# A change to a kernel

A Trainium2 kernel in Tile. Each change is traced through the code before it is run; then its result is given, and at the end why.

## The inputs

From the reference program:

~~~python
D_MODEL = 1024
BATCH = 1
SEQ = 128
DEPTH = 2
DEC_BATCH = 1
DEC_SEQ = 512
PAST_LEN = 128
GRID_W = 64
N_HEADS = 16
HEAD_DIM = D_MODEL // N_HEADS
D_RNN = D_MODEL // 2
RNN_HEADS = 8
RNN_BLOCK = D_RNN // RNN_HEADS
CONV_W = 4
D_FOURIER = D_MODEL // 2
FOURIER_GROUPS = 4
FOURIER_CH = D_FOURIER // FOURIER_GROUPS
D_IN_EVEN = 2 * D_RNN + D_FOURIER
D_OUT_EVEN = D_RNN + D_FOURIER
D_FF = 4 * D_MODEL
NA_ROWS = 8
NA_COLS = 16
C_SCALE = 8.0
N_EVEN = (DEPTH + 1) // 2
N_ODD = DEPTH // 2
ALPHA = (2 * DEPTH) ** 0.25
BETA = (8 * DEPTH) ** -0.25
LN_EPS = 1e-5
kernel_name = "hybrid_diffusion_rglru_fnet_natten_step"
~~~

The reference program's inputs, by name, type and shape:

~~~text
x_prompt: float32 [1, 128, 1024]
x_sample: float32 [1, 512, 1024]
c: float32 [1, 1024]
state_lru: float32 [1, 1, 2, 512]
cache_k: float32 [1, 1, 16, 128, 64]
cache_v: float32 [1, 1, 16, 128, 64]
c_ctx: float32 [1024]
ada_w: float32 [2, 1024, 6144]
ada_b: float32 [2, 6144]
ln1_g: float32 [2, 1024]
ln1_b: float32 [2, 1024]
ln2_g: float32 [2, 1024]
ln2_b: float32 [2, 1024]
w1: float32 [2, 1024, 4096]
b1: float32 [2, 4096]
w2: float32 [2, 4096, 1024]
b2: float32 [2, 1024]
e_w_in: float32 [1, 1024, 1536]
e_b_in: float32 [1, 1536]
e_conv_w: float32 [1, 4, 512]
e_conv_b: float32 [1, 512]
e_w_r: float32 [1, 2, 8, 64, 64]
e_b_r: float32 [1, 2, 512]
e_w_i: float32 [1, 2, 8, 64, 64]
e_b_i: float32 [1, 2, 512]
e_lam: float32 [1, 2, 512]
e_w_out: float32 [1, 1024, 1024]
e_b_out: float32 [1, 1024]
o_w_qkv: float32 [1, 1024, 3072]
o_b_qkv: float32 [1, 3072]
o_rpb: float32 [1, 16, 15, 31]
o_w_out: float32 [1, 1024, 1024]
o_b_out: float32 [1, 1024]
~~~

## The kernel

This version passes the check below. Parts that the changes do not touch are left out, as marked.

~~~python
import math
from contextlib import ExitStack
import numpy as np
import concourse.bass as bass
import concourse.tile as tile
from concourse import mybir
F32 = mybir.dt.float32
F32R = mybir.dt.float32r
AF = mybir.ActivationFunctionType
OP = mybir.AluOpType
PSUM = bass.MemoryType.PSUM
DRAM = bass.MemoryType.DRAM
D = 1024
TS = 512
TP = 128
T = TS + TP
NT = 5
DR = 512
DFF = 4096
NFB = 4
H = 16
HD = 64
GA = 384
GB = T - GA
ALPHA = 4.0 ** 0.25
EPS = 1e-5
CSCALE = 8.0
MASKED = -1e30
LN_ACT = 2
TAIL_POS = 2
PUMP_POS = 0
HT_PRI = 0
LEAD = 3
GC = 3
ADA_FIN = 2
X_FIRST = 3
W_AT = (2, 0, 0)
W_BY = (3, 3, 3, 3)
ADA_MLP = 2
PLAIN = 6
EARLY_P = (0, 1)
EARLY = 4
LN_HI = "pool"
LN_LO = ("dve", "dve")
PC_C = 0
PC_BIN = 16
PC_CW = 24
PC_CB = 40
PC_BR = 44
PC_BI = 52
PC_LAM = 60
PC_ST = 68
PC_B1 = 76
PC_BQ = 140
PC_BK = 148
PC_ADA = 156
PC_N = 172
(V_BOUT, V_LN1G0, V_LN1B0, V_LN2G0, V_LN2B0, V_B20, V_BV, V_BO, V_LN1G1, V_LN1B1, V_LN2G1, V_LN2B1, V_B21,
 V_BFOUR) = range(14)
def stream_plan():
    u = []
    u += [("in", m) for m in range(4)]
    u += [("gate", 0)]
    u += [("four", k) for k in range(4)]
# ... lines 65 to 80 left out
class Slots:
    def __init__(self, pool, tag, n):
        self.pool, self.tag, self.count = pool, tag, 0
        self.free = list(range(n))
    def get(self, shape, dtype=F32, last=False):
        i = self.free.pop(-1 if last else 0)
        self.count += 1
        t = self.pool.tile(shape, dtype, name=f"{self.tag}{i}_{self.count}", tag=f"{self.tag}{i}", bufs=1)
        return Slot(self, i, t)
class Slot:
    def __init__(self, mgr, i, t):
        self.mgr, self.i, self.t = mgr, i, t
    def done(self):
        assert self.i is not None
        self.mgr.free.append(self.i)
        self.i = None
class Half:
    def __init__(self, slot, i, left):
        self.slot, self.t, self.left = slot, slot.t[:, i], left
    def done(self):
        self.left.pop()
        if not self.left:
            self.slot.done()
class Kern:
    AHEAD = 2
    def __init__(self, ctx, nc, tc, a):
        self.nc, self.tc, self.a = nc, tc, a
        sb = ctx.enter_context(tc.tile_pool(name="sb", bufs=1))
        ps = ctx.enter_context(tc.tile_pool(name="ps", bufs=1, space=PSUM))
        dr = ctx.enter_context(tc.tile_pool(name="dr", bufs=1, space=DRAM))
        self.sb = sb
        self.R = Slots(sb, "R", 6)
        self.raw = Slots(sb, "raw", 3)
        self.sp = Slots(sb, "sp", 4)
        self.vec = Slots(sb, "vec", 4)
        self.n = Slots(sb, "n", 6)
        self.acc = Slots(sb, "acc", 1)
        self.bank = Slots(ps, "bank", 8)
        self.small_i = 0
        self.gscr = dr.tile([2, 2, 2, D], F32, name="gscr")
        self.xscr = dr.tile([NT, 128, D], F32, name="xscr")
        self.xsum = [[dr.tile([128, 512], F32, name=f"xsum{t}_{n}") for n in range(2)] for t in range(NT)]
        self.plan = stream_plan()
        self.pos = 0
        self.dma_pos = 0
        self.split_pos = 0
        self.sub = 0
        self.raws = []
        self.ready = []
        self.seen = 0
        self.extra = []
        self.ada_every = 0
        self.ada_done = set()
    def small(self, shape, dtype=F32, bufs=4, tag="sm"):
        self.small_i += 1
        return self.sb.tile(shape, dtype, name=f"{tag}_{self.small_i}", tag=tag, bufs=bufs)
    def psum(self, shape=None):
        return self.bank.get(shape or [128, 512])
    @staticmethod
    def paired(key):
        return key[0] == "w1" and key[2] >= PLAIN
    def split_unit(self, s, src, cols):
        self.nc.scalar.activation(s.t[:, 0, :cols], src[:, :cols], AF.Copy)
        self.nc.vector.tensor_tensor(out=s.t[:, 1, :cols], in0=src[:, :cols],
                                     in1=s.t[:, 0, :cols].bitcast(F32), op=OP.subtract)
    def pump(self):
        while self.raws:
            key = self.plan[self.split_pos] if self.split_pos < len(self.plan) else None
            pair = self.paired(key)
            if len(self.ready) >= (3 if pair else self.AHEAD) or not (self.sp.free or self.extra):
                break
            if pair and self.sub == 0 and len(self.raws) < 2:
                break
            s = self.sp.get([128, 2, 1024], F32R) if self.sp.free else self.extra.pop(0)
            if pair:
                self.split_pair(s)
            else:
# ... lines 158 to 161 left out
                self.split_pos += 1
            self.ready.append(s)
            self.fetch()
        self.fetch()
    def split_pair(self, s):
        nc = self.nc
        r = self.raws
        if self.sub == 0:
            r0, r1 = r[0].t, r[1].t
            self.sums = [self.vec.get([128, 1024]) for _ in range(2)]
            s1, s2 = (self.sums[0].t[:, i * 512:(i + 1) * 512] for i in range(2))
            s3, s4 = (self.sums[1].t[:, i * 512:(i + 1) * 512] for i in range(2))
            self.split_unit(s, r0, 1024)
            nc.gpsimd.tensor_tensor(out=s1, in0=r1[:, :512], in1=r1[:, 512:], op=OP.add)
            nc.gpsimd.tensor_tensor(out=s2, in0=s1, in1=r0[:, :512], op=OP.subtract)
            nc.gpsimd.tensor_tensor(out=s3, in0=r0[:, :512], in1=r1[:, :512], op=OP.subtract)
            nc.gpsimd.tensor_tensor(out=s4, in0=r0[:, 512:], in1=s2, op=OP.subtract)
            r.pop(0).done()
        elif self.sub < 3:
            self.split_unit(s, self.sums[self.sub - 1].t, 1024)
            self.sums[self.sub - 1].done()
        else:
            self.split_unit(s, r[0].t[:, 512:], 512)
# ... lines 185 to 187 left out
    def next_sub(self):
        if not self.ready:
            self.pump()
        s = self.ready.pop(0)
        self.pump()
        return s
    def add_extra(self):
        if self.raws:
            r = self.R.get([128, 2, 2, 1024], F32R)
            left = [0, 0]
            self.extra = [Half(r, i, left) for i in range(2)]
            self.pump()
    def fetch(self, n=8):
        while self.raw.free and self.dma_pos < len(self.plan) and n > 0:
            n -= 1
            r = self.raw.get([128, 1024])
            cols = 384 if self.plan[self.dma_pos] == ("dft", 2) else 1024
            self.nc.sync.dma_start(out=r.t[:, :cols], in_=self.a["wts"][self.dma_pos][:, :cols])
            self.raws.append(r)
            self.dma_pos += 1
    def next(self, key):
        self.seen += 1
        for _ in range(self.ada_every):
            next(self.ada, None)
        assert self.plan[self.pos] == key, (self.plan[self.pos], key)
        self.pos += 1
        if not self.ready:
            self.pump()
        s = self.ready.pop(0)
        self.pump()
        return s
    def mm(self, out, lhsT, rhs, start, stop):
        self.nc.tensor.matmul(out, lhsT, rhs, start=start, stop=stop)
    def ws_steps(self, key, src, groups, nk=8):
        s = self.next(key)
        outs = [self.psum() for _ in groups]
        for k in range(nk):
            wh, wl = s.t[:, 0, k * 128:(k + 1) * 128], s.t[:, 1, k * 128:(k + 1) * 128]
            hi, lo = src(k)
            for (c0, c1), o in zip(groups, outs):
                self.mm(o.t[:, :c1 - c0], wh, hi[:, c0:c1], k == 0, False)
                self.mm(o.t[:, :c1 - c0], wh, lo[:, c0:c1], False, False)
            for (c0, c1), o in zip(groups, outs):
                self.mm(o.t[:, :c1 - c0], wl, hi[:, c0:c1], False, k == nk - 1)
            if k < nk - 1:
                yield None
        s.done()
        yield outs
    def ws(self, key, src, groups=((0, GA), (GA, T)), nk=8):
        for r in self.ws_steps(key, src, groups, nk):
            pass
        return r
    def ws_part(self, key, src, g, prev):
        s = self.next(key) if prev is None else prev[0]
        o = self.psum()
        v = o.t[:, :g[1] - g[0]]
        for k in range(8):
            wh, wl = s.t[:, 0, k * 128:(k + 1) * 128], s.t[:, 1, k * 128:(k + 1) * 128]
            hi, lo = src(k)
            self.mm(v, wh, hi[:, g[0]:g[1]], k == 0, False)
            self.mm(v, wh, lo[:, g[0]:g[1]], False, False)
            self.mm(v, wl, hi[:, g[0]:g[1]], False, k == 7)
        if prev is None:
            return s, o
        s.done()
        return [prev[1], o]
    def tok_mm(self, o, s, kk, k, src, t, start, stop):
        hi, lo = src(k)
        wh, wl = s.t[:, 0, kk * 512:(kk + 1) * 512], s.t[:, 1, kk * 512:(kk + 1) * 512]
        c = slice(t * 128, (t + 1) * 128)
        self.mm(o, hi[:, c], wh, start, False)
        self.mm(o, hi[:, c], wl, False, False)
        self.mm(o, lo[:, c], wh, False, stop)
    def tok_k_outer(self, keys, ks, src, tiles=range(NT)):
        outs = {}
        last = len(keys) - 1
        for i, key in enumerate(keys):
            s = self.next(key)
            for t in tiles:
                if i == 0:
                    outs[t] = self.psum()
                for kk in range(2):
                    self.tok_mm(outs[t].t, s, kk, ks[i] * 2 + kk, src, t, i == 0 and kk == 0,
                                i == last and kk == 1)
            s.done()
        return outs
    def units_all(self, keys):
        return [self.next(k) for k in keys]
    def load_vec(self, i, n=D):
        v = self.vec.get([128, 1024])
        src = self.a["vecs"]
        self.nc.sync.dma_start(out=v.t[:, :n], in_=bass.AP(tensor=src.tensor, offset=src.offset + i * D,
                                                           ap=[[0, 128], [1, n]]))
        return v
    def load_gates(self, l, which):
        g = []
        for cond in range(2):
            v = self.vec.get([128, 1024])
            self.nc.sync.dma_start(out=v.t[:, :D], in_=self.gscr[l, which, cond:cond + 1, :].to_broadcast([128, D]))
            g.append(v)
        return g
    def split_to(self, hi, lo, src, eng="act", lo_eng="dve"):
        if eng == "act":
            self.nc.scalar.activation(hi, src, AF.Copy)
        else:
            self.nc.gpsimd.tensor_scalar(hi, src, 1.0, 0.0, op0=OP.mult, op1=OP.add)
        (self.nc.vector if lo_eng == "dve" else self.nc.gpsimd).tensor_tensor(
            out=lo, in0=src, in1=hi.bitcast(F32), op=OP.subtract)
    def rstd(self, src, gran=512):
        nc = self.nc
        st = self.small([128, 2, 6], tag="bn", bufs=3)
        for i in range(2):
            nc.vector.bn_stats(st[:, i, :], src[:, i * 512:(i + 1) * 512])
        mv = self.small([128, 2], tag="mv", bufs=4)
        nc.vector.bn_aggr(mv, st)
        rs = self.small([128, 2], tag="rs", bufs=4)
        nc.vector.tensor_scalar(rs[:, 0:1], mv[:, 1:2], EPS, None, op0=OP.add)
        nc.gpsimd.tensor_tensor(out=rs[:, 1:2], in0=rs[:, 0:1], in1=self.mhalf, op=OP.pow)
        return mv[:, 0:1], rs[:, 1:2]
    def ada_setup(self):
        nc = self.nc
        s = self.small([128, 8, 32], tag="cx", bufs=2)
        nc.vector.memset(s, 0.0)
        nc.scalar.activation(s[:, :, 0:2], self.pack[:, PC_C:PC_C + 16].rearrange("p (k c) -> p k c", c=2), AF.Silu)
        self.s = s
        self.mod = [self.sb.tile([128, 4, 2, 8], F32, name=f"mod{l}", tag=f"mod{l}") for l in range(2)]
    def ada_load(self, l, g, k, half, dst):
        c0 = g * 2048 + half * 1024
        self.nc.sync.dma_start(out=dst, in_=self.a["ada_w"][l, k * 128:(k + 1) * 128, c0:c0 + 1024])
    def ada_mm(self, bank, k, half, w):
        for q in range(2):
            g = half * 2 + q
            self.mm(bank[g * 32:(g + 1) * 32, :], self.s[:, k, :], w[:, q * 512:(q + 1) * 512], k == 0, k == 7)
    def ada_finish(self, l, g, bank):
# ... lines 322 to 330 left out
        for part in range(2):
            g0 = 2 * part
            dst = {(0, 0): 0, (0, 1): 1, (1, 1): 2, (2, 0): 3}.get((g, part))
            if dst is None:
                which = 0 if g == 1 else 1
                for gg in range(2):
                    nc.gpsimd.dma_start(
                        out=self.gscr[l, which, :, gg * 512:(gg + 1) * 512],
                        in_=row[(g0 + gg) * 32:(g0 + gg) * 32 + 2, :])
# ... lines 340 to 343 left out
            v = tr.t.rearrange("p (j r) -> p r j", j=4)
            for cond in range(2):
                for gg in range(2):
                    nc.vector.tensor_scalar(self.mod[l][:, dst, cond, gg * 4:gg * 4 + 4],
                                            v[:, (g0 + gg) * 32 + cond, :], float(dst % 2), None, op0=OP.add)
            tr.done()
        ab.done()
    def ada_gen(self, groups):
# ... lines 352 to 354 left out
        def fill():
            nonlocal i
            while i < len(todo) and len(q) < 2:
                w = self.n.get([128, 1024], last=i >= 2)
                self.ada_load(*todo[i], w.t)
                q.append(w)
                i += 1
        fill()
        yield
        bank = fin = prev = None
        for l, g, k, half in todo:
# ... lines 366 to 371 left out
            if k == 7 and half == 1:
                fin = self.ada_finish(l, g, bank)
                next(fin)
            if half == 1:
                yield
                if k == ADA_FIN and fin is not None:
                    next(fin, None)
                    fin = None
                    self.ada_done.add(prev)
            if k == 7:
                prev = (l, g)
        if fin is not None:
            next(fin, None)
            self.ada_done.add(prev)
    def ada_sum_gen(self, l):
        nc = self.nc
        todo = [(p, k) for p in range(6) for k in range(8)]
        q = []
        i = 0
        def fill():
            nonlocal i
            while i < len(todo) and len(q) < 2:
                w = self.n.get([128, 1024], last=i >= 2)
                p, k = todo[i]
                nc.sync.dma_start(out=w.t, in_=self.a["ada_w"][l, k * 128:(k + 1) * 128, p * 1024:(p + 1) * 1024])
                q.append(w)
                i += 1
        fill()
        yield
        acc = fin = None
        for p, k in todo:
            if fin is not None:
                next(fin, None)
            w = q.pop(0)
            if k == 0:
                acc = self.acc.get([128, 2, 1024])
            f = [self.s[:, k, cond:cond + 1] for cond in range(2)]
            if k == 0:
                nc.vector.tensor_scalar(acc.t[:, 0, :], w.t, f[0], None, op0=OP.mult)
                nc.scalar.activation(acc.t[:, 1, :], w.t, AF.Copy, scale=f[1])
            else:
                nc.vector.scalar_tensor_tensor(acc.t[:, 0, :], w.t, f[0], acc.t[:, 0, :], op0=OP.mult, op1=OP.add)
                nc.scalar.activation(w.t, w.t, AF.Copy, scale=f[1])
                nc.gpsimd.tensor_tensor(out=acc.t[:, 1, :], in0=acc.t[:, 1, :], in1=w.t, op=OP.add)
            w.done()
            fill()
            if k == 7:
                fin = self.ada_sum_finish(l, p, acc)
            yield
        for _ in fin:
            yield
    def ada_sum_finish(self, l, p, acc):
        nc = self.nc
        ab = self.n.get([128, 1024])
        b = self.a["ada_b"]
        for cond in range(2):
            nc.sync.dma_start(out=ab.t[cond * 64:(cond + 1) * 64, :512], in_=bass.AP(
                tensor=b.tensor, offset=b.offset + l * 6144 + p * 1024, ap=[[512, 2], [0, 32], [1, 512]]))
        bank = self.psum()
        for cond in range(2):
            for hf in range(2):
                g = cond * 2 + hf
                self.mm(bank.t[g * 32:(g + 1) * 32, :], self.ones, acc.t[:, cond, hf * 512:(hf + 1) * 512], True, True)
        acc.done()
        row = ab.t[:, 512:1024]
        nc.vector.tensor_tensor(out=row, in0=bank.t, in1=ab.t[:, :512], op=OP.add)
        bank.done()
        yield
        dst = {0: 0, 1: 1, 3: 2, 4: 3}.get(p)
        if dst is None:
            for cond in range(2):
                for hf in range(2):
                    g = cond * 2 + hf
                    nc.gpsimd.dma_start(out=self.gscr[l, p // 3, cond:cond + 1, hf * 512:(hf + 1) * 512],
                                        in_=row[g * 32:g * 32 + 1, :])
        else:
# ... lines 448 to 450 left out
            v = tr.t.rearrange("p (j r) -> p r j", j=4)
            for cond in range(2):
                for hf in range(2):
                    nc.vector.tensor_scalar(self.mod[l][:, dst, cond, hf * 4:hf * 4 + 4],
                                            v[:, (cond * 2 + hf) * 32, :], float(dst % 2), None, op0=OP.add)
            tr.done()
        ab.done()
        if p == 5:
            self.ada_done |= {(l, 1), (l, 2)}
    def ada_flush(self, l):
        while not {(l, 1), (l, 2)} <= self.ada_done:
            next(self.ada, None)
    def evac_gated(self, o, x, t, n, gates, sums=None):
        nc = self.nc
        c = slice(n * 512, (n + 1) * 512)
        tmp = self.n.get([128, 1024])
        nc.vector.tensor_tensor(out=tmp.t[:, :512], in0=o.t, in1=gates[t // 4].t[:, c], op=OP.mult)
        o.done()
        if sums is None:
            nc.gpsimd.tensor_tensor(out=x[:, t, c], in0=x[:, t, c], in1=tmp.t[:, :512], op=OP.add)
        else:
            nc.vector.scalar_tensor_tensor(x[:, t, c], tmp.t[:, :512], 1.0, x[:, t, c], op0=OP.mult, op1=OP.add,
                                           accum_out=sums[:, n:n + 1])
        tmp.done()
    def make_base(self, x, gates, bias, tmp_done=None):
        nc = self.nc
        for cond in range(2):
            gb = self.n.get([128, 1024])
            nc.gpsimd.tensor_tensor(out=gb.t, in0=gates[cond].t[:, :D], in1=bias.t[:, :D], op=OP.mult)
            for t in (range(4) if cond == 0 else range(4, 5)):
                nc.vector.scalar_tensor_tensor(x[:, t, :], x[:, t, :], ALPHA, gb.t, op0=OP.mult, op1=OP.add)
            gb.done()
    def ln_var(self, src, m):
        nc = self.nc
        nc.scalar.activation(self.junk, src, AF.Square, bias=m[:, 2:3], accum_out=m[:, 4:5])
        nc.vector.tensor_scalar(m[:, 5:6], m[:, 4:5], 1.0 / D, EPS, op0=OP.mult, op1=OP.add)
        nc.gpsimd.tensor_tensor(out=m[:, 3:4], in0=m[:, 5:6], in1=self.mhalf, op=OP.pow)
    def ln_tail(self, x, t, m, gv, bv, keep):
        nc = self.nc
# ... lines 490 to 505 left out
    def ln_norm(self, src):
        nc = self.nc
        mu, rs = self.rstd(src)
        nb = self.small([128, 1], tag="nb", bufs=4)
        nc.vector.scalar_tensor_tensor(nb, mu, -1.0, rs, op0=OP.mult, op1=OP.mult)
        n = self.n.get([128, 1024])
        nc.scalar.activation(n.t, src, AF.Identity, bias=nb, scale=rs)
        return n
    def ln_to_hT(self, n, t, l, which, hT):
        with self.tc.high_priority(HT_PRI):
            self.ln_to_hT_(n, t, l, which, hT)
    def ln_to_hT_(self, n, t, l, which, hT):
        nc = self.nc
        cond = t // 4
# ... lines 520 to 541 left out
    def chunks(regs):
        return lambda k: (regs[k // 4].t[:, k % 4, 0, :], regs[k // 4].t[:, k % 4, 1, :])
    def start(self):
        nc, a = self.nc, self.a
        self.pack = self.sb.tile([128, PC_N], F32, name="pack", tag="pack")
        self.ident = self.sb.tile([128, 128], F32, name="ident", tag="ident")
        self.mhalf = self.sb.tile([128, 1], F32, name="mhalf", tag="mhalf")
        nc.vector.memset(self.mhalf, -0.5)
        self.ones = self.sb.tile([128, 32], F32, name="ones", tag="ones")
        nc.vector.memset(self.ones, 1.0)
        self.junk = self.sb.tile([128, D], mybir.dt.bfloat16, name="junk", tag="junk")
        self.sel = self.sb.tile([128, 4], F32, name="sel", tag="sel")
# ... lines 554 to 558 left out
        def load_x(t):
            nc.sync.dma_start(out=x.t[:, t, :], in_=a["x0"][t * 128:(t + 1) * 128, :])
        def load_q(q):
            for i in range(q * 4, q * 4 + 4):
                nc.sync.dma_start(out=ws[i], in_=a["ada0"][i])
# ... lines 564 to 624 left out
        hT = [self.R.get([128, 4, 2, T], F32R)]
        outs = [[self.psum(), self.psum()] for _ in range(3)]
        first = []
        def prod(i, c, h):
            wh = first[i].t[:, 0, c * 128:(c + 1) * 128]
            wl = first[i].t[:, 1, c * 128:(c + 1) * 128]
            for (c0, c1), o in zip(((0, GA), (GA, T)), outs[i]):
                v = o.t[:, :c1 - c0]
                self.mm(v, wh, h[:, 0, c0:c1], c == 0, False)
                self.mm(v, wh, h[:, 1, c0:c1], False, False)
            for (c0, c1), o in zip(((0, GA), (GA, T)), outs[i]):
                self.mm(o.t[:, :c1 - c0], wl, h[:, 0, c0:c1], False, c == 7)
# ... lines 637 to 667 left out
    def conv(self, outs, cc, xc, xhl):
        nc = self.nc
        p = self.pack
        xp = self.n.get([128, 1024])
        b = p[:, PC_BIN + cc:PC_BIN + cc + 1]
        for c0, c1 in ((0, 2), (514, 518), (646, 647)):
            nc.gpsimd.memset(xp.t[:, c0:c1], 0.0)
        nc.scalar.activation(xp.t[:, 2:2 + GA], outs[0].t[:, :GA], AF.Identity, bias=b)
        nc.scalar.activation(xp.t[:, 2 + GA:2 + TS], outs[1].t[:, :TS - GA], AF.Identity, bias=b)
        nc.scalar.activation(xp.t[:, 518:646], outs[1].t[:, TS - GA:GB], AF.Identity, bias=b)
        for o in outs:
            o.done()
        w = [p[:, PC_CW + cc * 4 + k:PC_CW + cc * 4 + k + 1] for k in range(4)]
        cb = p[:, PC_CB + cc:PC_CB + cc + 1]
        for o0, i0, n in ((0, 0, TS), (TS, 516, TP)):
            d = xc[:, o0:o0 + n]
            nc.vector.tensor_scalar(d, xp.t[:, i0:i0 + n], w[0], cb, op0=OP.mult, op1=OP.add)
            for k in range(1, 4):
                nc.vector.scalar_tensor_tensor(d, xp.t[:, i0 + k:i0 + k + n], w[k], d, op0=OP.mult, op1=OP.add)
        xp.done()
        self.split_to(xhl[:, 0, :], xhl[:, 1, :], xc)
# ... lines 689 to 708 left out
    def rg(self, hf, RI, A, XC):
        nc = self.nc
        js = [(d, c2, d * 2 + c2, d * 4 + hf * 2 + c2) for c2 in range(2) for d in range(2)]
        for d, c2, j, col in js:
            r = RI[:, j, 0, :]
            nc.gpsimd.tensor_tensor(out=RI[:, j, 1, :], in0=RI[:, j, 1, :], in1=XC[:, hf * 2 + c2, :], op=OP.mult)
            nc.scalar.activation(A[j], r, AF.Exp, scale=self.nsp8[:, col:col + 1])
            nc.scalar.activation(r, r, AF.Tanh, scale=self.sp8[:, col:col + 1])
            a2 = self.n.get([128, 1024])
            nc.scalar.activation(a2.t[:, :T], A[j], AF.Square)
            nc.vector.scalar_tensor_tensor(r, a2.t[:, :T], 1.0, r, op0=OP.add, op1=OP.mult)
            a2.done()
        for d, c2, j, col in js:
# ... lines 722 to 733 left out
            fin = T - 1 if d == 0 else TS
            nc.gpsimd.tensor_copy(self.newst[:, col:col + 1], h[:, fin:fin + 1])
            if d == 1:
                nc.gpsimd.tensor_tensor(out=XC[:, hf * 2 + c2, :], in0=RI[:, c2, 1, :], in1=h, op=OP.add)
    def softplus_consts(self):
        nc = self.nc
        lam = self.pack[:, PC_LAM:PC_LAM + 8]
        w = self.sb.tile([128, 7, 8], F32, name="spw", tag="spw")
        e, s, s2, q, p, self.sp8, self.nsp8 = (w[:, i, :] for i in range(7))
        nc.vector.tensor_scalar(q, lam, -1.0, None, op0=OP.mult)
        nc.vector.tensor_tensor(out=q, in0=q, in1=lam, op=OP.min)
        nc.scalar.activation(e, q, AF.Exp)
        nc.vector.tensor_scalar(s, e, 2.0, None, op0=OP.add)
        nc.vector.reciprocal(s, s)
        nc.vector.tensor_tensor(out=s, in0=s, in1=e, op=OP.mult)
        nc.vector.tensor_tensor(out=s2, in0=s, in1=s, op=OP.mult)
        nc.vector.tensor_scalar(p, s2, 1.0 / 17, 1.0 / 15, op0=OP.mult, op1=OP.add)
        for c in (13, 11, 9, 7, 5, 3, 1):
            nc.vector.tensor_tensor(out=p, in0=p, in1=s2, op=OP.mult)
            nc.vector.tensor_scalar(p, p, 1.0 / c, None, op0=OP.add)
        nc.vector.tensor_tensor(out=p, in0=p, in1=s, op=OP.mult)
        nc.vector.tensor_scalar(q, lam, -1.0, 0.0, op0=OP.mult, op1=OP.max)
        nc.vector.scalar_tensor_tensor(p, p, 2.0, q, op0=OP.mult, op1=OP.add)
        nc.vector.tensor_scalar(self.sp8, p, CSCALE, None, op0=OP.mult)
        nc.vector.tensor_scalar(self.nsp8, p, -CSCALE, None, op0=OP.mult)
    def to_grid(self, hi, lo, full):
        def perm(v):
            return v[:, :TS].rearrange("p (r u c) -> p u r c", r=8, u=8)
        def flat(v):
            return v[:, :TS].rearrange("p (u r c) -> p u r c", r=8, u=8)
        self.split_to(flat(hi), flat(lo), perm(full))
        self.split_to(hi[:, TS:], lo[:, TS:], full[:, TS:])
    def even_mixer(self, hT, first):
        nc = self.nc
        src = self.chunks(hT)
        self.newst = self.sb.tile([128, 8], F32, name="newst", tag="newst")
        XCG = self.R.get([128, 2, 4, T])
        XC, XG = XCG.t[:, 0], XCG.t[:, 1]
        xh = self.R.get([128, 4, 2, T], F32R)
        self.softplus_consts()
        self.ada_every = 1
        for cc in range(3):
            self.conv(first[cc], cc, XC[:, cc, :], xh.t[:, cc])
        outs = self.ws(("in", 3), src)
        self.conv(outs, 3, XC[:, 3, :], xh.t[:, 3])
        A = [self.vec.get([128, 1024]) for _ in range(4)]
        Av = [v.t[:, :T] for v in A]
        RI = self.R.get([128, 4, 2, T])
        self.gates_mm(0, xh.t[:, 0:2], RI.t)
        self.rg(0, RI.t, Av, XC)
        RI.done()
        gb = self.n.get([128, 1024])
        vecs = self.a["vecs"]
        nc.sync.dma_start(out=gb.t[:, :512], in_=bass.AP(tensor=vecs.tensor, offset=vecs.offset + V_BFOUR * D,
                                                         ap=[[0, 128], [1, 512]]))
        U = self.R.get([128, NT, 2, 512], F32R)
        outs = self.tok_k_outer([("four", k) for k in range(4)], range(4), src)
        for t in range(NT):
            f = self.n.get([128, 1024])
            nc.vector.tensor_tensor(out=f.t[:, :512], in0=outs[t].t, in1=gb.t[:, :512], op=OP.add)
            outs[t].done()
            self.split_to(U.t[:, t, 0, :], U.t[:, t, 1, :], f.t[:, :512], eng="pool")
            f.done()
        gb.done()
        RI = self.R.get([128, 4, 2, T])
# ... lines 799 to 804 left out
        def gate_chunk(cc):
            outs = self.ws(("in", 4 + cc), src)
            b = self.pack[:, PC_BIN + 4 + cc:PC_BIN + 5 + cc]
            for (c0, c1), o in zip(((0, GA), (GA, T)), outs):
                nc.scalar.activation(XG[:, cc, c0:c1], o.t[:, :c1 - c0], AF.Identity, bias=b)
                o.done()
        for cc in range(GC):
            gate_chunk(cc)
        UT = self.R.get([128, 4, 2, T], F32R)
# ... lines 814 to 824 left out
        for s in d:
            s.done()
        d = self.next(("dft", 2))
        w = d.t
        for cc in range(4):
# ... lines 830 to 843 left out
        YA = self.R.get([128, 4, 2, T], F32R)
# ... lines 845 to 853 left out
        gates = self.load_gates(0, 0)
# ... lines 855 to 860 left out
    def yb_out(self, UT, d):
# ... lines 862 to 865 left out
        for cc in range(4):
            A, B = self.psum(), self.psum()
# ... lines 868 to 890 left out
        d.done()
    def tail_first(self, key, ks, src, outs, first=NT):
        self.add_extra()
        u = [self.next(key(0, ks[0]))]
        for i in range(2):
            if i == 1:
                u.append(self.next(key(0, ks[1])))
            for t in range(first):
                if i == 0:
                    outs[t] = self.psum()
                for kk in range(2):
                    self.tok_mm(outs[t].t, u[i], kk, ks[i] * 2 + kk, src, t, i == 0 and kk == 0, False)
                yield
            if first == NT:
                u[i].done()
        for t in range(first, NT):
            outs[t] = self.psum()
            for i in range(2):
                for kk in range(2):
                    self.tok_mm(outs[t].t, u[i], kk, ks[i] * 2 + kk, src, t, i == 0 and kk == 0, False)
                if t == NT - 1:
                    u[i].done()
                yield
    def tail(self, key, ks, src, x, gates, vg, vb, l, which, hT, fill, outs=None):
        if outs is None:
            outs = {}
            for _ in self.tail_first(key, ks, src, outs):
                pass
        units = [(n, k, self.next(key(n, k))) for n, k in [(0, ks[2]), (0, ks[3])] + [(1, k) for k in ks]]
        pend = []
        for t in range(NT):
            sums = self.small([128, 8], tag="ln", bufs=12)
            o = outs[t]
            for i, (n, k, s) in enumerate(units):
                if i == 2:
                    o = self.psum()
                for kk in range(2):
                    self.tok_mm(o.t, s, kk, k * 2 + kk, src, t, i == 2 and kk == 0, i in (1, 5) and kk == 1)
                if t == NT - 1:
                    s.done()
                    if PUMP_POS == 0:
                        self.pump()
                if i in (1, 5):
                    self.evac_gated(o, x, t, n, gates, sums)
                if i == TAIL_POS and len(pend) == 2:
                    self.ln_to_hT(pend[0][0], pend[0][1], l, which, hT)
                    pend.pop(0)
            w = self.ln_tail(x, t, sums, vg, vb, hT is not None)
            self.pump()
            if hT is not None:
                pend.append((w, t))
            else:
                fill(t)
        return [(lambda p=p: self.ln_to_hT(p[0], p[1], l, which, hT)) for p in pend]
    def mlp_evac(self, outs, l, m, dst):
        nc = self.nc
        b = self.pack[:, PC_B1 + l * 32 + m:PC_B1 + l * 32 + m + 1]
        f = self.n.get([128, 1024])
        v = f.t[:, :T]
        for (c0, c1), o in zip(((0, GA), (GA, T)), outs):
            nc.scalar.activation(v[:, c0:c1], o.t[:, :c1 - c0], AF.Identity, bias=b)
            o.done()
        nc.vector.scalar_tensor_tensor(v, v, 0.0, v, op0=OP.max, op1=OP.mult)
        self.split_to(dst[:, 0, :], dst[:, 1, :], v)
        f.done()
    HT = T // 2
    def block_mm(self, s, off, B, c0):
        o = self.psum()
        v = o.t[:, :self.HT]
        for c in range(4):
            w = slice(off + c * 128, off + (c + 1) * 128)
            hi, lo = B.t[:, c, 0, c0:c0 + self.HT], B.t[:, c, 1, c0:c0 + self.HT]
            self.mm(v, s.t[:, 0, w], hi, c == 0, False)
            self.mm(v, s.t[:, 0, w], lo, False, False)
            self.mm(v, s.t[:, 1, w], hi, False, c == 3)
        return o, v
    def token_sums(self, hT):
        nc = self.nc
        H2 = self.HT
        T12, T34 = (self.R.get([128, 4, 2, T], F32R) for _ in range(2))
        def full(i, j, g):
            f = self.n.get([128, 1024])
            v = f.t[:, :2 * H2].rearrange("p (c q) -> p c q", c=2)
            hi, lo = (hT[i].t[:, 2 * g:2 * g + 2, w, j * H2:(j + 1) * H2].bitcast(F32) for w in range(2))
            nc.gpsimd.tensor_tensor(out=v, in0=hi, in1=lo, op=OP.add)
            return f, v
        def put(dst, j, g, v):
            hi, lo = (dst.t[:, 2 * g:2 * g + 2, w, j * H2:(j + 1) * H2] for w in range(2))
            self.split_to(hi, lo, v)
        for g in range(2):
            fa, a = full(0, 1, g)
            fb, t1 = full(0, 0, g)
            nc.vector.tensor_tensor(out=t1, in0=a, in1=t1, op=OP.subtract)
            put(T12, 0, g, t1)
            fc, t2 = full(1, 1, g)
            nc.vector.tensor_tensor(out=a, in0=t2, in1=a, op=OP.subtract)
            put(T34, 0, g, a)
            fa.done()
            nc.vector.tensor_tensor(out=t2, in0=t2, in1=t1, op=OP.subtract)
            put(T12, 1, g, t2)
            fb.done()
            fd, t4 = full(1, 0, g)
            nc.vector.tensor_tensor(out=t4, in0=t2, in1=t4, op=OP.subtract)
            put(T34, 1, g, t4)
            fc.done()
            fd.done()
        return T12, T34
    def w1_pair(self, l, m, hT, sums, dst):
        nc = self.nc
        H2 = self.HT
        T12, T34 = sums
        b = [self.pack[:, PC_B1 + l * 32 + m + i:PC_B1 + l * 32 + m + i + 1] for i in range(2)]
        f = [self.n.get([128, 1024]) for _ in range(2)]
        c11, c12, t1 = (f[0].t[:, i * H2:(i + 1) * H2] for i in range(3))
        c21, c22, u2 = (f[1].t[:, i * H2:(i + 1) * H2] for i in range(3))
        assert self.plan[self.pos][0] == "w1" and self.plan[self.pos][1:] == (l, m), self.plan[self.pos]
        self.pos += 2
        stt, tt = nc.vector.scalar_tensor_tensor, nc.vector.tensor_tensor
        def out(i):
            v = f[i].t[:, :T]
            nc.vector.scalar_tensor_tensor(v, v, 0.0, v, op0=OP.max, op1=OP.mult)
            self.split_to(dst[i][:, 0, :], dst[i][:, 1, :], v, lo_eng=("dve", "pool")[i])
            f[i].done()
        s = self.next_sub()
        o, p = self.block_mm(s, 0, hT[0], 0)
        nc.scalar.activation(t1, p, AF.Copy)
        o.done()
        o, p = self.block_mm(s, 512, hT[1], 0)
        stt(c11, p, b[0], t1, op0=OP.add, op1=OP.add)
        o.done()
        s.done()
        s = self.next_sub()
        o, p = self.block_mm(s, 512, T12, H2)
        tt(out=u2, in0=p, in1=t1, op=OP.add)
        o.done()
        o5, p5 = self.block_mm(s, 0, T12, 0)
        tt(out=c12, in0=p5, in1=u2, op=OP.add)
        s.done()
        s = self.next_sub()
        o, p = self.block_mm(s, 0, T34, 0)
        stt(c21, p, b[1], u2, op0=OP.add, op1=OP.add)
        o.done()
        tt(out=c22, in0=p5, in1=c21, op=OP.add)
        o5.done()
        o, p = self.block_mm(s, 512, hT[1], H2)
        stt(c12, p, b[0], c12, op0=OP.add, op1=OP.add)
        o.done()
        s.done()
        s = self.next_sub()
        out(0)
        o, p = self.block_mm(s, 0, T34, H2)
        tt(out=c21, in0=c21, in1=p, op=OP.subtract)
        o.done()
        s.done()
        self.pump()
        out(1)
    def evac_sum(self, o, t, n, gates):
        nc = self.nc
        tmp = self.n.get([128, 1024])
        nc.vector.tensor_tensor(out=tmp.t[:, :512], in0=o.t, in1=gates[t // 4].t[:, n * 512:(n + 1) * 512], op=OP.mult)
        o.done()
        nc.gpsimd.dma_start(out=self.xsum[t][n], in_=tmp.t[:, :512], accum_op=OP.add)
        tmp.done()
    def mlp(self, l, x, hT, pending, ln2, nxt_hT, out_cb):
        nc = self.nc
        src = self.chunks(hT)
        gates = sums = None
        self.ada_every = 0
        for b in range(NFB):
            h1 = [self.R.get([128, 4, 2, T], F32R)]
            early = {}
            if b == 0:
                for m in range(EARLY):
                    early[m] = self.ws_part(("w1", l, m), src, (0, GA), None)
                    for i in range(2):
                        if m == EARLY_P[i]:
                            pending[i]()
                gates = self.load_gates(l, 1)
                b2 = self.load_vec(V_B20 if l == 0 else V_B21)
                sums = self.token_sums(hT)
                self.make_base(x.t, gates, b2)
                b2.done()
                for t in range(NT):
                    for n in range(2):
                        nc.sync.dma_start(out=self.xsum[t][n], in_=x.t[:, t, n * 512:(n + 1) * 512])
                x.done()
                if l == 0:
                    self.ada = self.ada_sum_gen(1)
                    next(self.ada)
            h1.append(self.R.get([128, 4, 2, T], F32R))
            hs = self.chunks(h1)
            m = 0
            while m < 8:
                if self.paired(("w1", l, b * 8 + m)):
                    self.w1_pair(l, b * 8 + m, hT, sums, [h1[(m + i) // 4].t[:, (m + i) % 4] for i in range(2)])
                    m += 2
                    continue
                if m in early:
                    outs = self.ws_part(None, src, (GA, T), early[m])
                else:
                    outs = self.ws(("w1", l, b * 8 + m), src)
                self.mlp_evac(outs, l, b * 8 + m, h1[m // 4].t[:, m % 4])
                m += 1
            if b < NFB - 1:
                self.ada_every = ADA_MLP if l == 0 else 0
                for n in range(2):
                    outs = self.tok_k_outer([("w2", l, b, n, k) for k in range(4)], range(4), hs)
                    for t in range(NT):
                        self.evac_sum(outs[t], t, n, gates)
                self.ada_every = 0
            else:
                for r in [*hT, *sums]:
                    r.done()
                x = self.R.get([128, NT, D])
                for t in range(NT):
                    for n in range(2):
                        nc.sync.dma_start(out=x.t[:, t, n * 512:(n + 1) * 512], in_=self.xsum[t][n])
                vg, vb = self.load_vec(ln2[0]), self.load_vec(ln2[1])
                if l == 0:
                    self.ada_flush(1)
                new = [self.R.get([128, 4, 2, T], F32R) for _ in range(2)] if nxt_hT else None
                pend = self.tail(lambda n, k: ("w2", l, b, n, k), range(4), hs, x.t, gates, vg, vb, l + 1, 0, new,
                                 out_cb and (lambda t: out_cb(x, t)))
                vg.done()
                vb.done()
                for g in gates:
                    g.done()
            for r in h1:
                r.done()
        return new, pend, x
    KEY0 = (0, 64, 192, 256)
    OWN = (0, 64, 192, 256)
    NBR = (128, 320, 320, 128)
    CTX = (256, 192, 64, 0)
    BIAS = (((0, 256, 512), (256, 384, 192)), ((0, 320, 0), (320, 384, 448)),
            ((0, 64, 0), (64, 384, 192)), ((0, 128, 192), (128, 384, 768)))
    def vproj(self, hf, src, V, bv):
        nc = self.nc
        units = self.units_all([("v", hf, k) for k in range(4)])
        for t in range(NT):
            o = self.psum()
            for k in range(4):
                for kk in range(2):
                    self.tok_mm(o.t, units[k], kk, k * 2 + kk, src, t, k == 0 and kk == 0, k == 3 and kk == 1)
                if t == NT - 1:
                    units[k].done()
            nc.vector.tensor_tensor(out=V.t[:, t * 512:(t + 1) * 512], in0=o.t, in1=bv.t[:, hf * 512:(hf + 1) * 512],
                                    op=OP.add)
            o.done()
            yield
        for i, b in ((0, 1), (1, 2)):
            dst = V.t[:, 2560 + i * 512:3072 + i * 512]
            nc.gpsimd.tensor_copy(dst[0:64, :], V.t[0:64, (b + 1) * 512:(b + 2) * 512])
            nc.gpsimd.tensor_copy(dst[64:128, :], V.t[64:128, (b - 1) * 512:b * 512])
        nc.gpsimd.dma_start(out=self.a["new_v"][8 * hf:8 * hf + 8].rearrange("h s d -> s h d"),
                            in_=V.t[:, 4 * 512:5 * 512].rearrange("s (h d) -> s h d", h=8))
    def vctx_load(self, hf, V):
        self.nc.sync.dma_start(out=V.t[:, 3584:4096].rearrange("s (h d) -> s h d", h=8),
                               in_=self.a["cache_v"][8 * hf:8 * hf + 8].rearrange("h s d -> s h d"))
    def proj(self, j, src, qk, st):
        nc = self.nc
        kc = self.small([128, 2, 64], tag="kc", bufs=1)
        nc.sync.dma_start(out=kc, in_=self.a["cache_k"][2 * j:2 * j + 2].rearrange("h s d -> s h d"))
        for ty, key in enumerate(("q", "k")):
            for r in self.ws_steps((key, j), src, ((0, GA), (GA, T))):
                if r is None:
                    yield
            f = self.n.get([128, 1024])
            v = f.t[:, :T]
# ... lines 1160 to 1163 left out
            for (c0, c1), o in zip(((0, GA), (GA, T)), r):
                nc.scalar.activation(v[:, c0:c1], o.t[:, :c1 - c0], AF.Identity, bias=b, scale=sc)
                o.done()
            if ty == 0:
# ... lines 1168 to 1185 left out
    def attention(self, qks, st, V, oT, filler, steps):
        nc = self.nc
        S = {}
        rpb = {}
        def load_rpb(j, h):
            if j < 8:
                rpb[j, h] = self.vec.get([128, 1024])
                nc.sync.dma_start(out=rpb[j, h].t, in_=self.a["rpb"][2 * j + h])
# ... lines 1194 to 1223 left out
        def stage2(j, b):
            for h in range(2):
                p, m, n = S[j, b, h]
                nc.vector.reciprocal(m[:, 5:6], m[:, 4:5])
                if b in (1, 2):
                    nc.gpsimd.tensor_scalar(p.t[:, 384:448], p.t[:, 0:64], m[:, 5:6], 1.0, op0=OP.mult, op1=OP.mult)
                nc.gpsimd.tensor_scalar(p.t[:, :n], p.t[:, :n], m[:, 5:6], 1.0, op0=OP.mult, op1=OP.mult)
# ... lines 1231 to 1277 left out
        done = total = 0
# ... lines 1279 to 1299 left out
        for _ in range(2):
# ... lines 1301 to 1304 left out
    def odd_mixer(self, x, hT, pending):
        nc = self.nc
        src = self.chunks(hT)
        self.bq8 = self.sb.tile([128, 8], F32, name="bq8", tag="bq8")
        nc.vector.tensor_scalar(self.bq8, self.pack[:, PC_BQ:PC_BQ + 8], 0.125, None, op0=OP.mult)
        gates = self.load_gates(1, 0)
# ... lines 1311 to 1318 left out
        V = self.R.get([128, 5120])
        self.vctx_load(0, V)
        for t, _ in enumerate(self.vproj(0, src, V, bv)):
            if t in (1, 2):
                pending[t - 1]()
        QK = self.R.get([128, 2, 2, 2, T], F32R)
# ... lines 1325 to 1342 left out
        def filler():
            next(gen, None)
        for _ in range(16 + LEAD):
# ... lines 1346 to 1350 left out
        for _ in gen:
# ... lines 1352 to 1354 left out
        gates = self.load_gates(1, 0)
# ... lines 1356 to 1358 left out
        hT, first = self.start()
        x, gates, ys, ysrc = self.even_mixer(hT, first)
        vg, vb = self.load_vec(V_LN1G0), self.load_vec(V_LN1B0)
        self.ada_flush(0)
        hT = [self.R.get([128, 4, 2, T], F32R) for _ in range(2)]
# ... lines 1364 to 1368 left out
        hT, pend, x = self.mlp(0, x, hT, pend, (V_LN2G0, V_LN2B0), True, None)
        x, gates, oT, outs = self.odd_mixer(x, hT, pend)
        vg, vb = self.load_vec(V_LN1G1), self.load_vec(V_LN1B1)
        osrc = self.chunks(oT)
        hT = [self.R.get([128, 4, 2, T], F32R) for _ in range(2)]
# ... lines 1374 to 1379 left out
        def out_cb(x, t):
            nc.sync.dma_start(out=self.a["y"][t * 128:(t + 1) * 128, :], in_=x.t[:, t, :])
        self.mlp(1, x, hT, pend, (V_LN2G1, V_LN2B1), False, out_cb)
def _grid_order(x):
    return x.reshape(8, 8, 8, -1).transpose(1, 0, 2, 3).reshape(512, -1)
def _from_grid(x):
    return x.reshape(8, 8, 8, -1).transpose(1, 0, 2, 3).reshape(512, -1)
# ... lines 1387 to 1402 left out
    def block(b, u0):
        p = np.arange(128)
        qc = (2 * b + p // 64) * 8 + p % 8
        qr = (p % 64) // 8
        s = np.arange(256)
        kc = (u0 + s // 64) * 8 + s % 8
        kr = (s % 64) // 8
        start = np.clip(qc - 8, 0, 48)
        ok = (kc[None] >= start[:, None]) & (kc[None] < start[:, None] + 16)
        off = (kr[None] - qr[:, None] + 7) * 31 + np.clip(kc[None] - qc[:, None] + 15, 0, 30)
        return np.where(ok, off, 15 * 31)
# ... lines 1414 to 1416 left out
def _rows(w, m):
    return w[:, m * 128:(m + 1) * 128].reshape(8, 128, 128).transpose(1, 0, 2).reshape(128, 1024)
def _mov(w, n, k):
    return w[k * 256:(k + 1) * 256, n * 512:(n + 1) * 512].reshape(2, 128, 512).transpose(1, 0, 2).reshape(128, 1024)
# ... lines 1421 to 1458 left out
    def col(v):
        return v.reshape(-1, 128).T
# ... lines 1461 to 1486 left out
OUTS = {"y": (T, D), "new_lru": (128, 8), "new_k": (H, TP, HD), "new_v": (H, TP, HD)}
def collect(r):
    y = r["y"]
    return (y[TS:][None], _from_grid(y[:TS])[None], r["new_lru"].T.reshape(1, 1, 2, DR),
            r["new_k"][None, None], r["new_v"][None, None])
def build(nc, tc, a):
    with ExitStack() as ctx:
        k = Kern(ctx, nc, tc, a)
        k.run()
def kernel(**inputs):
# ... lines 1497 to 1501 left out
    for name, v in layout(inputs).items():
        v = np.ascontiguousarray(v)
        arrays[f"in_{name}_dram"] = v
        a[name] = nc.dram_tensor(f"in_{name}_dram", v.shape, mybir.dt.from_np(v.dtype), kind="ExternalInput").ap()
    for name, shape in OUTS.items():
        a[name] = nc.dram_tensor(f"out_{name}_dram", shape, F32, kind="ExternalOutput").ap()
# ... lines 1508 to 1512 left out
~~~

## The check

Each version is built for the chip and then run in the instruction-level simulator with its race detector on. The run must end, and the outputs must be finite and agree with the reference within bounds. A version can fail by a data race, a semaphore race, a deadlock, NaN or inf, wrong values, a read of memory that it has not written, or a refusal by the build. The simulator fills memory that was never written with NaN and refuses most reads of bytes that still belong to an earlier tile. Tile gives a tile its slot at its first write; tiles of one tag take their slots in the order in which the code first writes them, while other ready work may be reordered; a deadlock over slots is found when the kernel is built.

## Change 1, to the kernel above

~~~diff
--- before.py
+++ after.py
@@ -36,10 +36,12 @@
 X_FIRST = 3
 W_AT = (2, 0, 0)
 W_BY = (3, 3, 3, 3)
-ADA_MLP = 2
-PLAIN = 6
+ADA_W1 = 2.0
+ADA_W2 = (1.0, 1.75, 1.75)
+PLAIN = 8
 EARLY_P = (0, 1)
 EARLY = 4
+X_OUT = 3
 LN_HI = "pool"
 LN_LO = ("dve", "dve")
 PC_C = 0
@@ -129,7 +131,8 @@
         self.ready = []
         self.seen = 0
         self.extra = []
-        self.ada_every = 0
+        self.ada_rate = self.ada_due = 0.0
+        self.side = None
         self.ada_done = set()
     def small(self, shape, dtype=F32, bufs=4, tag="sm"):
         self.small_i += 1
@@ -207,8 +210,12 @@
             self.dma_pos += 1
     def next(self, key):
         self.seen += 1
-        for _ in range(self.ada_every):
+        self.ada_due += self.ada_rate
+        while self.ada_due >= 1.0:
+            self.ada_due -= 1.0
             next(self.ada, None)
+        if self.side is not None:
+            next(self.side, None)
         assert self.plan[self.pos] == key, (self.plan[self.pos], key)
         self.pos += 1
         if not self.ready:
@@ -408,11 +415,11 @@
             f = [self.s[:, k, cond:cond + 1] for cond in range(2)]
             if k == 0:
                 nc.vector.tensor_scalar(acc.t[:, 0, :], w.t, f[0], None, op0=OP.mult)
-                nc.scalar.activation(acc.t[:, 1, :], w.t, AF.Copy, scale=f[1])
+                nc.vector.tensor_scalar(acc.t[:, 1, :], w.t, f[1], None, op0=OP.mult)
             else:
-                nc.vector.scalar_tensor_tensor(acc.t[:, 0, :], w.t, f[0], acc.t[:, 0, :], op0=OP.mult, op1=OP.add)
-                nc.scalar.activation(w.t, w.t, AF.Copy, scale=f[1])
-                nc.gpsimd.tensor_tensor(out=acc.t[:, 1, :], in0=acc.t[:, 1, :], in1=w.t, op=OP.add)
+                for cond in range(2):
+                    nc.vector.scalar_tensor_tensor(acc.t[:, cond, :], w.t, f[cond], acc.t[:, cond, :],
+                                                   op0=OP.mult, op1=OP.add)
             w.done()
             fill()
             if k == 7:
@@ -964,37 +971,42 @@
             self.mm(v, s.t[:, 0, w], lo, False, False)
             self.mm(v, s.t[:, 1, w], hi, False, c == 3)
         return o, v
-    def token_sums(self, hT):
+    def token_sums(self, hT, sums):
         nc = self.nc
         H2 = self.HT
-        T12, T34 = (self.R.get([128, 4, 2, T], F32R) for _ in range(2))
+        sums.append(self.R.get([128, 4, 2, T], F32R))
         def full(i, j, g):
             f = self.n.get([128, 1024])
             v = f.t[:, :2 * H2].rearrange("p (c q) -> p c q", c=2)
             hi, lo = (hT[i].t[:, 2 * g:2 * g + 2, w, j * H2:(j + 1) * H2].bitcast(F32) for w in range(2))
             nc.gpsimd.tensor_tensor(out=v, in0=hi, in1=lo, op=OP.add)
             return f, v
-        def put(dst, j, g, v):
-            hi, lo = (dst.t[:, 2 * g:2 * g + 2, w, j * H2:(j + 1) * H2] for w in range(2))
+        def put(i, j, g, v):
+            if i == len(sums):
+                sums.append(self.R.get([128, 4, 2, T], F32R))
+            hi, lo = (sums[i].t[:, 2 * g:2 * g + 2, w, j * H2:(j + 1) * H2] for w in range(2))
             self.split_to(hi, lo, v)
         for g in range(2):
             fa, a = full(0, 1, g)
             fb, t1 = full(0, 0, g)
             nc.vector.tensor_tensor(out=t1, in0=a, in1=t1, op=OP.subtract)
-            put(T12, 0, g, t1)
+            put(0, 0, g, t1)
+            yield
             fc, t2 = full(1, 1, g)
             nc.vector.tensor_tensor(out=a, in0=t2, in1=a, op=OP.subtract)
-            put(T34, 0, g, a)
+            put(1, 0, g, a)
             fa.done()
+            yield
             nc.vector.tensor_tensor(out=t2, in0=t2, in1=t1, op=OP.subtract)
-            put(T12, 1, g, t2)
+            put(0, 1, g, t2)
             fb.done()
             fd, t4 = full(1, 0, g)
+            yield
             nc.vector.tensor_tensor(out=t4, in0=t2, in1=t4, op=OP.subtract)
-            put(T34, 1, g, t4)
+            put(1, 1, g, t4)
             fc.done()
             fd.done()
-        return T12, T34
+            yield
     def w1_pair(self, l, m, hT, sums, dst):
         nc = self.nc
         H2 = self.HT
@@ -1008,7 +1020,11 @@
         stt, tt = nc.vector.scalar_tensor_tensor, nc.vector.tensor_tensor
         def out(i):
             v = f[i].t[:, :T]
-            nc.vector.scalar_tensor_tensor(v, v, 0.0, v, op0=OP.max, op1=OP.mult)
+            if i == 0:
+                nc.scalar.activation(v, v, AF.Relu)
+                nc.scalar.activation(v, v, AF.Square)
+            else:
+                nc.vector.scalar_tensor_tensor(v, v, 0.0, v, op0=OP.max, op1=OP.mult)
             self.split_to(dst[i][:, 0, :], dst[i][:, 1, :], v, lo_eng=("dve", "pool")[i])
             f[i].done()
         s = self.next_sub()
@@ -1054,8 +1070,9 @@
     def mlp(self, l, x, hT, pending, ln2, nxt_hT, out_cb):
         nc = self.nc
         src = self.chunks(hT)
-        gates = sums = None
-        self.ada_every = 0
+        gates = None
+        sums = []
+        self.ada_rate = self.ada_due = 0.0
         for b in range(NFB):
             h1 = [self.R.get([128, 4, 2, T], F32R)]
             early = {}
@@ -1067,16 +1084,12 @@
                             pending[i]()
                 gates = self.load_gates(l, 1)
                 b2 = self.load_vec(V_B20 if l == 0 else V_B21)
-                sums = self.token_sums(hT)
                 self.make_base(x.t, gates, b2)
                 b2.done()
-                for t in range(NT):
-                    for n in range(2):
-                        nc.sync.dma_start(out=self.xsum[t][n], in_=x.t[:, t, n * 512:(n + 1) * 512])
-                x.done()
                 if l == 0:
                     self.ada = self.ada_sum_gen(1)
                     next(self.ada)
+                    self.ada_rate = ADA_W1
             h1.append(self.R.get([128, 4, 2, T], F32R))
             hs = self.chunks(h1)
             m = 0
@@ -1090,14 +1103,25 @@
                 else:
                     outs = self.ws(("w1", l, b * 8 + m), src)
                 self.mlp_evac(outs, l, b * 8 + m, h1[m // 4].t[:, m % 4])
+                if m == X_OUT:
+                    for t in range(NT):
+                        for n in range(2):
+                            nc.sync.dma_start(out=self.xsum[t][n], in_=x.t[:, t, n * 512:(n + 1) * 512])
+                    x.done()
                 m += 1
             if b < NFB - 1:
-                self.ada_every = ADA_MLP if l == 0 else 0
+                self.ada_rate = ADA_W2[b] if l == 0 else 0.0
+                if b == 0:
+                    self.side = self.token_sums(hT, sums)
                 for n in range(2):
                     outs = self.tok_k_outer([("w2", l, b, n, k) for k in range(4)], range(4), hs)
                     for t in range(NT):
                         self.evac_sum(outs[t], t, n, gates)
-                self.ada_every = 0
+                self.ada_rate = 0.0
+                if b == 0:
+                    for _ in self.side:
+                        pass
+                    self.side = None
             else:
                 for r in [*hT, *sums]:
                     r.done()
~~~

### Trace

1. Hunks in order.
 - Constants: `ADA_MLP` goes; `ADA_W1 = 2.0`, `ADA_W2`, `X_OUT = 3` come; `PLAIN` goes from 6 to 8.
 - `__init__`: `self.ada_every = 0` becomes `self.ada_rate = self.ada_due = 0.0`, plus `self.side = None`.
 - `next`: the loop over `ada_every` becomes an accumulator over `ada_rate`; `side` takes one step per call.
 - `ada_sum_gen`: the second condition moves from ScalarE and GpSimd to VectorE (tag acc, n).
 - `token_sums`: becomes a generator that appends two R slots to `sums`, holding n slots across yields.
 - `w1_pair.out(0)`: VectorE relu-square becomes two ScalarE activations.
 - `mlp`: new rates; `token_sums` moves into w2 of block 0; the `x` to `xsum` DMAs and `x.done()` move behind m == 3.

2. Is `PLAIN = 8` consistent with the pair loop? `paired` is `key[2] >= PLAIN`. Block 0 has w1 indices 0..7, so all are plain; blocks 1 to 3 have 8..31, all paired, beginning on an even index. `stream_plan` and `layout` are partly left out, so whether the packed weights follow `PLAIN` is not visible. No finding is drawn from that.

3. Does `if m == X_OUT` fire again in later blocks, on a freed `x`? In block 1, m = 0 has key index 8, paired, and `continue` skips the test; the same holds at m = 2, 4, 6 and in blocks 2 and 3. In block 0 it fires once at m = 3. `make_base(x.t, gates, b2)` is issued before it, and `evac_sum` adds into `xsum` only in w2, after it. Order is kept through tracked tiles.

4. R slots, six of them. In block 0: `hT` 2, `x` 1, `h1` 2 make 5; at m = 3 `x.done()` leaves 4. The first side step takes T12 (5), the second `put(1, ...)` takes T34 (6). Block 1: `h1` is released and taken again, 2 + 2 + 2 = 6. The old code also stood at 6 (hT, x, h1[0], two sums), so the peak has not risen.

5. n slots, six. `ada_sum_gen` holds two in `q` and, between the two parts of `ada_sum_finish`, `ab`: 3. `token_sums` holds fa, fb at the first yield; then fc joins (3) and fa leaves; fb, fc at the second; fb leaves and fd enters, fc, fd at the third; none at the fourth. Its peak of 3 with ada's 3 gives 6. `evac_sum` takes one beside at most 2 + 3, again 6. `free.pop(0)` does not meet an empty list there. In `w1_pair` two more beside at most 3 gives 5, and `next_sub` advances neither generator.

6. Does the side finish before its readers? w2 of block 0 calls `next` 2 x 4 = 8 times. The generator has 2 x 4 = 8 yields, so g = 1's last `put` is done at call 8; `for _ in self.side` drains the rest. `T12, T34 = sums` in block 1 then unpacks a list of length 2. `t1` lives in fb, released only after `t2 - t1`; `t2` lives in fc, released after `t2 - t4`. No early release.

7. Ada for layer 1: block 0's w1 calls `next` in the main loop only for m = 4..7 (m = 0..3 use `ws_part` with `prev`), giving 8 steps; w2 gives 8, 14, 14. That is 44 of 48 plus finish. `ada_flush(1)` runs the rest, and `p == 5` adds both keys, so that loop ends. At k = 0 of the next p, `next(fin)` performs `acc.done()` before `self.acc.get`, so the single acc slot suffices. PSUM during w2: five outs plus one or two is below eight.

8. New operands. `tensor_scalar(acc.t[:, 1, :], w.t, f[1], ...)` has a [128, 1] fp32 pointer scalar, the form already used with `f[0]`. `activation(v, v, AF.Relu)` then Square runs over a 640-column fp32 SBUF slice in place; max(v,0) squared equals the old max(v,0)·v. Legal on ScalarE.

9. Does every user of the removed attribute follow the rename? `next` now reads only `self.ada_rate`: `self.ada_due += self.ada_rate`. The printed `even_mixer` has, after `self.softplus_consts()`, the line `self.ada_every = 1`, and no hunk touches it. It creates an attribute nobody reads. Left-out lines are the same in both versions, so none can set `ada_rate`. Its value is 0.0 from `__init__`, and the first other assignment is in `mlp`. Thus throughout `even_mixer`, at ("in", 3), the four ("four", k), the ("in", 4 + cc) and ("dft", 2) calls, `ada_due` stays 0.0 and `next(self.ada, None)` is never reached from `next`.

10. What depended on those steps? `ada_finish` writes the gates: `which = 0 if g == 1 else 1`, then `nc.gpsimd.dma_start(out=self.gscr[l, which, ...])`. That code runs only when `self.ada` is stepped; group 1 needs its eight k, plus `ADA_FIN` of the following group to reach the part after the yield. `even_mixer` itself ends with `gates = self.load_gates(0, 0)`, which reads `self.gscr[0, 0, cond:cond + 1, :]`. The only printed catch-up, `self.ada_flush(0)`, stands in `run` after `even_mixer` has returned. In program order the read of `gscr[0, 0]` therefore precedes its write.

11. Could something unseen step the generator first? Lines 845 to 853, just before `load_gates(0, 0)`, and parts of `start`, `gates_mm` and `ada_gen` are left out. A direct catch-up loop there would rescue the read; no printed line shows one, and the flush in `run` would then be partly redundant. Tile orders a read behind writes already traced; with none traced the load has nothing to wait for. Its source is `gscr`, a DRAM tile that no earlier printed line writes; layer 1's writes come later still.

12. Consequence: the broadcast DMA brings unwritten DRAM into the two gate tiles, and `make_base` and `evac_gated` multiply by it. The simulator's fill would be NaN, but the unwritten read itself is met earlier than any NaN in an output.

13. Weighing: slots, banks, side order and `xsum` order close. The stale `self.ada_every = 1` does not: on every schedule the gate load for layer 0 is traced before the gate writes, unless a left-out line steps the generator. The forecast is a read of never-written memory at `load_gates(0, 0)`; NaN, or a refusal by the build over the same tile, are the nearer alternatives.

Verdict before the run: it reads memory that it has not written, or goes out of bounds (chance of passing: 12 in 100).

### Result

The version produced NaN or inf.

~~~text
NonfiniteError: gscr_63 has 131072 nan elements, 100%
~~~

## Trying a fix

Steps 9 and 10 found this: the stale `self.ada_every = 1` leaves the rate at 0.0. The 131072 NaN elements of `gscr_63` are 128 x 1024, one broadcast read by `load_gates(0, 0)`. The line must set `self.ada_rate`; no other printed line uses the old name.

~~~diff
--- before.py
+++ after.py
@@ -779,5 +779,5 @@
         xh = self.R.get([128, 4, 2, T], F32R)
         self.softplus_consts()
-        self.ada_every = 1
+        self.ada_rate = 1.0
         for cc in range(3):
             self.conv(first[cc], cc, XC[:, cc, :], xh.t[:, cc])
~~~

With rate 1.0 each call of `next` takes exactly one step of `self.ada`, as before the change, so the layer 0 gates are written ahead of their load. `mlp` resets rate and remainder to 0.0. What remains is the part of the change that the NaN hid: six n slots at the tightest point of block 0, and whether the left-out plan follows `PLAIN = 8`. The printed counts close, so a pass is likely. Chance of passing: 88 in 100.

The patched version passed the check.

The pass confirms that the missing steps in `even_mixer` were the fault, and no second one showed; the patched version was not run on a chip. The patch cures it: one step of `self.ada` per call of `next` there puts the gate writes ahead of the load again. That one step per call is enough rests on left-out lines of `even_mixer`, `ada_gen` and `ada_finish`; the kernel before the change used the same pace, and the pass bears it out. It adds no other order and gives up nothing of the change, whose remaining hunks were tested only together. No other printed place needs mending.

## Why change 1 failed

In straight code the only writes of a load's source that Tile by itself orders the load behind are those traced before it, and what was never written holds the simulator's fill; the first part comes from step 11, the second from the check. In the passing kernel the same line fed `for _ in range(self.ada_every)`, which stepped the generator at each `next`. On a chip the load would fetch whatever that DRAM held and give wrong gates: harm by the code's order, not run.

The trace in hindsight. The forecast had the right place, the layer 0 gate load. Step 9 decided it with the name that nobody reads, and step 10 added that `ada_flush(0)` comes too late; both hold. Only the kind of report differed: step 13 and the verdict put a read of unwritten memory first and NaN second.

Recounts agree on 8 + 8 + 14 + 14 = 44 of 48 steps, 8 yields for 8 calls, and R at 6. For n, the 6 of step 5, which the try repeats as the tightest point of block 0, is a bound that is not reached. `ada_sum_gen` takes 8 steps in w1, so it holds `ab` at call 1 of w2, where the side generator holds two slots, and releases it at call 2, before the side generator reaches three. Both calls peak at 5, and no later call of block 0 goes higher. The bound for `evac_sum` in step 5 is looser than needed too: it runs after calls 4 and 8, when the side generator holds none.

Steps 10 and 11 leaned on left-out lines of `even_mixer`, `ada_gen` and `ada_finish`. The result settles step 11's doubt: no hidden loop stepped the generator in time. The patched version's pass also settles step 2's doubt about `PLAIN = 8` and the packed weights.

To carry over. When a change renames an attribute that paces a generator, search every assignment of the old name, since a leftover one fails silently in Python; then check that each DRAM row the generator writes is still traced before its first load.
